# A change to a kernel

A Trainium2 kernel in Tile. Each change is traced through the code before it is run; then its result is given, and at the end why.

## The inputs

From the reference program:

~~~python
D_MODEL = 1024
BATCH = 1
SEQ = 512
DEPTH = 2
DEC_BATCH = 1
DEC_SEQ = 64
PAST_LEN = 1024
CHUNK = 64
Q_BLOCK = 128
LEFT_CHUNKS = 8
BAND_CHUNKS = LEFT_CHUNKS + 1
LEFT_CTX = LEFT_CHUNKS * CHUNK
REL_CLIP = 128
N_REL = 2 * REL_CLIP + 1
EPS = 1e-6
NEG = -1e30
ROPE_THETA = 10000.0
FORGET_BIAS_INIT = 3.0
A_HEADS = 8
A_Q_LORA = 256
A_KV_LORA = 128
A_NOPE = 64
A_ROPE = 32
A_V = 64
A_WIDTH = A_HEADS * A_V
A_SCALE = (A_NOPE + A_ROPE) ** -0.5
B_HEADS = 8
B_DIM = 64
B_WIDTH = B_HEADS * B_DIM
C_HEADS = 8
C_DIM = 64
C_WIDTH = C_HEADS * C_DIM
D_HEADS = 8
D_DIM = 64
D_WIDTH = D_HEADS * D_DIM
N_EVEN = (DEPTH + 1) // 2
N_ODD = DEPTH // 2
EVEN_SIZES = (A_Q_LORA, A_KV_LORA, A_ROPE, A_WIDTH, B_WIDTH, B_WIDTH, B_WIDTH, B_WIDTH)
EVEN_IN = A_Q_LORA + A_KV_LORA + A_ROPE + A_WIDTH + 4 * B_WIDTH
ODD_SIZES = (C_WIDTH, C_WIDTH, C_WIDTH, C_WIDTH, D_WIDTH, D_WIDTH, D_WIDTH, D_HEADS, D_WIDTH)
ODD_IN = 4 * C_WIDTH + 4 * D_WIDTH + D_HEADS
~~~

The reference program's inputs, by name, type and shape:

~~~text
x_prompt: float32 [1, 512, 1024]
x_sample: float32 [1, 64, 1024]
cache_mla_ckv: float32 [1, 1, 1024, 128]
cache_mla_krope: float32 [1, 1, 1024, 32]
cache_sb_k: float32 [1, 1, 1024, 8, 64]
cache_sb_v: float32 [1, 1, 1024, 8, 64]
cache_band_k: float32 [1, 1, 512, 8, 64]
cache_band_v: float32 [1, 1, 512, 8, 64]
cache_fox_k: float32 [1, 1, 1024, 8, 64]
cache_fox_v: float32 [1, 1, 1024, 8, 64]
cache_fox_logf: float32 [1, 1, 1024, 8]
norm_pre: float32 [2, 1024]
norm_post: float32 [2, 1024]
w_in_even: float32 [1, 1024, 2976]
a_q_norm: float32 [1, 256]
a_w_uq: float32 [1, 256, 8, 96]
a_kv_norm: float32 [1, 128]
a_w_uk: float32 [1, 128, 8, 64]
a_w_uv: float32 [1, 128, 8, 64]
w_out_even: float32 [1, 1024, 1024]
w_in_odd: float32 [1, 1024, 4104]
c_rel_bias: float32 [1, 8, 257]
d_forget_bias: float32 [1, 8]
w_out_odd: float32 [1, 1024, 1024]
~~~

## The kernel

This version passes the check below. Parts that the changes do not touch are left out, as marked.

~~~python
from contextlib import ExitStack
import numpy as np
import concourse.bass as bass
import concourse.tile as tile
from concourse import mybir
from concourse.masks import make_identity
from concourse._compat import with_exitstack
F32 = mybir.dt.float32
F32R = mybir.dt.float32r
BF16 = mybir.dt.bfloat16
AF = mybir.ActivationFunctionType
ALU = mybir.AluOpType
AX = mybir.AxisListType
P = 128
D = 1024
KT = D // P
S = 512
NT = S // P
DS = 64
TT = S + DS
PAST = 1024
H = 8
NPAIR = H // 2
CL = 512
EPS = 1e-6
BIG = 1e30
# ... lines 27 to 29 left out
def f32(ap):
    return ap.bitcast(F32)
@with_exitstack
def kernel_body(ctx: ExitStack, tc: tile.TileContext, a: dict, o: dict):
    nc = tc.nc
    pool = lambda name, bufs=1, **kw: ctx.enter_context(tc.tile_pool(name=name, bufs=bufs, **kw))
    cp = pool("consts")
    wp = pool("weights")
    bp = pool("big")
    pp = pool("psum", space=bass.MemoryType.PSUM)
    dp = pool("dram", space=bass.MemoryType.DRAM)
    rings = {}
    cnt = [0]
    def nm(s):
        cnt[0] += 1
        return f"{s}_{cnt[0]}"
    def open_pool(**bufs):
        st = ExitStack()
        p = st.enter_context(tc.tile_pool(name=nm("rings"), bufs=1))
        for tag, n in bufs.items():
            rings[tag] = (p, n)
        return st, p
    def ring(shape, dt, tag, name=None):
        p, n = rings[tag]
# ... lines 54 to 65 stand in the diff
    v3 = lambda ap: ap.rearrange("p (a b) -> p a b", a=2)
    nc.scalar.preload_act_table_set("natural_log_exp_and_others")
    ident = cp.tile([P, P], F32, name="ident")
    make_identity(nc, ident)
    identb = cp.tile([P, P], BF16, name="identb")
    nc.vector.tensor_copy(out=identb, in_=ident)
    def tri_mask(name, val, base, n=P, rows=P):
        m = cp.tile([P, n], BF16, name=name)
        nc.gpsimd.memset(m, 0.0)
        for r0 in range(0, P, rows):
            nc.gpsimd.affine_select(
                out=m[r0:r0 + rows], in_=m[r0:r0 + rows], pattern=[[-1, n]],
                compare_op=ALU.is_ge, fill=val, base=base, channel_multiplier=1)
# ... lines 79 to 82 left out
    m_foxs = tri_mask("m_foxs", BIG, 0, n=DS, rows=DS)
    m_chk = cp.tile([P, P], BF16, name="m_chk")
    nc.gpsimd.memset(m_chk, 0.0)
    nc.gpsimd.memset(m_chk[0:64, 64:128], BIG)
    mhalf = cp.tile([P, 1], F32, name="mhalf")
    nc.gpsimd.memset(mhalf, -0.5)
    PT = []
    for hq in range(2):
        PT.append([cp.tile([P, 2 * hq + 2, 256], F32R, name=f"pt{hq}{x}") for x in "hl"])
# ... lines 92 to 94 left out
    def w_split(src, shape):
        raw = wp.tile(shape, F32, name=nm("wraw"), tag="wraw", bufs=2)
        hi = wp.tile(shape, F32R, name=nm("whi"), tag="whi", bufs=4)
        lo = wp.tile(shape, F32R, name=nm("wlo"), tag="wlo", bufs=4)
        nc.sync.dma_start(raw, src)
        nc.scalar.copy(hi, raw)
# ... lines 101 to 142 left out
    def tm_chunk(src, n, hT, hsT, prompt_cb, sdst, order=range(NT)):
        np_ = src.shape[0]
        kp = KT // np_
        ws = [w_split(src[i], [P, kp, n]) for i in range(np_)]
        for t in order:
            ps = psA()
            for k in range(KT):
                hi, lo = ws[k // kp]
                for m, (x, w) in enumerate(((0, hi), (0, lo), (1, hi))):
                    nc.tensor.matmul(ps[:, :n], hT[:, k, x, t * P:(t + 1) * P], w[:, k % kp, :],
                                     start=(k == 0 and m == 0), stop=(k == KT - 1 and m == 2))
            prompt_cb(t, ps)
        ps = psA()
        for k in range(KT):
            for m, w in enumerate(ws[k // kp]):
                nc.tensor.matmul(ps[:, :n], hsT[:, k, :], w[:, k % kp, :],
                                 start=(k == 0 and m == 0), stop=(k == KT - 1 and m == 1))
        nc.scalar.copy(sdst, ps[DS:P, :n])
# ... lines 161 to 163 left out
    def new_mech(pool, name):
        m = Mech()
        m.qbh, m.qbl = (pool.tile([P, NPAIR, P], F32R, name=name + x) for x in ("qbh", "qbl"))
        m.ks = pool.tile([P, NPAIR, DS], F32, name=name + "ks")
# ... lines 168 to 172 left out
    def qk_pair(m, p, wq, wk, qs, hT, kdst, ksdst):
        pair = Mech()
        pair.qq = [Rr([P, S]), Rr([P, S])]
        sides = [(slice(64 * s, 64 * s + 64), slice(64 - 64 * s, 128 - 64 * s)) for s in range(2)]
        def q_cb(ps, c0, c1):
            cs = slice(c0, c0 + 256)
            for s, (me, ot) in enumerate(sides):
                q = pair.qq[s]
                nc.scalar.activation(q[me, cs], ps[me, :256], AF.Copy, scale=qs)
                nc.vector.scalar_tensor_tensor(out=q[ot, cs], in0=ps[me, :256], scalar=qs, in1=f32(q[me, cs]),
                                               op0=ALU.mult, op1=ALU.subtract)
                if c1 == TT:
                    sm = slice(256, 256 + DS)
                    nc.scalar.activation(m.qbh[me, p, me], ps[me, sm], AF.Copy, scale=qs)
# ... lines 187 to 193 stand in the diff
            cs = slice(c0, c0 + 256)
            nc.scalar.copy(kf[:, cs], ps[:, :256])
            if c1 == TT:
                nc.vector.tensor_copy(out=m.ks[:, p], in_=ps[:, 256:256 + DS])
            for s, (me, ot) in enumerate(sides):
                k = pair.kk[s]
                nc.vector.tensor_copy(out=k[me, cs], in_=kf[me, cs])
                nc.sync.dma_start(f32(k[ot, cs]), f32(k[me, cs]))
                nc.gpsimd.tensor_sub(pair.kl[me, cs], kf[me, cs], f32(k[me, cs]))
        ws_tile(wk, hT, k_cb)
# ... lines 204 to 216 stand in the diff
    def put_v(dst, src):
        s4 = src.rearrange("p (a s d) -> p a s d", s=2, d=64)
        d4 = dst.rearrange("p a (s d) -> p a s d", s=4)[:, :, ::3, :]
        nc.vector.tensor_copy(out=d4, in_=s4)
        nc.vector.tensor_sub(dst[:, :, 64:192].rearrange("p a (s d) -> p a s d", s=2), s4, f32(d4))
# ... lines 222 to 228 stand in the diff
            put_v(m.v[c, t], vf)
        tm_chunk(w, 256, hT, hsT, cb, m.vn[:, cs])
    def head_out(m, p, s, score, post, tmp, banks=(psS, psS)):
        po = psU()
        for hq, (ph, pl) in enumerate(PT):
            for i in (2 * hq, 2 * hq + 1):
# ... lines 235 to 238 left out
                t = psT()
                for j in range(i + 1):
                    nc.tensor.transpose(t[:, j * P:(j + 1) * P], w[:, j * P:(j + 1) * P], ident)
                tv = t[:, :n].rearrange("p (a b) -> p a b", b=P)
                at = slice(i % 2 * P, (i % 2 + 1) * P)
                nc.scalar.copy(ph[:, :i + 1, at], tv)
                nc.vector.tensor_sub(pl[:, :i + 1, at], tv, f32(ph[:, :i + 1, at]))
            for j in range(2 * hq + 2):
                for x in (ph, pl):
                    nc.tensor.matmul(po[:, hq * 256:(hq + 1) * 256], m.v[p // 2, j][:, p % 2, s * P:(s + 1) * P], x[:, j, :],
                                     start=(j == 0 and x is ph), stop=(j == 2 * hq + 1 and x is pl))
        me, ot = slice(64 * s, 64 * s + 64), slice(64 - 64 * s, 128 - 64 * s)
        nc.scalar.activation(tmp[me], po[ot], AF.Copy, scale=gsc[0])
# ... lines 252 to 258 stand in the diff
    def qk_score(pair, s, mask):
        me = slice(64 * s, 64 * s + 64)
        def score(i, n, ps):
            q = slice(i * P, (i + 1) * P)
            w = max(n, 256)
            nc.tensor.matmul(ps[:, :w], pair.qq[s][:, q], pair.kk[s][:, :w], start=True, stop=False)
            nc.tensor.matmul(ps[:, :w], pair.qq[s][me, q], pair.kl[me, :w], start=False, stop=(mask is None))
            if mask is not None:
                nc.tensor.matmul(ps[:, n - P:n], identb, mask, start=False, stop=True)
        return score
    def softmax_tail(src, n, mn, w, eng):
        sm = St([P, 1])
        nc.scalar.activation(w[:, :n], src, AF.Exp, bias=mn, scale=-1.0, accum_out=sm)
# ... lines 272 to 275 left out
    def stick(ps, ab, carry=None, keep=False):
# ... lines 277 to 289 left out
    def chunks_of(ncached):
        out, k = [], 0
        step = 384 if ncached == PAST else 256
# ... lines 293 to 297 left out
    def s_pt(w, wd):
        nb, rest = wd // P, wd % P
# ... lines 300 to 304 left out
        ph, pl = ring([P, 384], F32R, "sP"), ring([P, 384], F32R, "sP")
        for r, c0, c1 in ((P, 0, nb * P),) + (((rest, nb * P, (nb + 1) * P),) if rest else ()):
            nc.scalar.copy(ph[:r, c0:c1], t[:r, c0:c1])
            nc.vector.tensor_sub(pl[:r, c0:c1], t[:r, c0:c1], f32(ph[:r, c0:c1]))
        return ph, pl
    def s_pv(po, ph, pl, vt, vnew, wd, first, last):
        nb, rest = wd // P, wd % P
# ... lines 312 to 320 left out
    def s_keys(kdram, c, new=None):
        k0, wd, nw = c
        raw = ring([P, 384], F32, "kraw")
        nc.sync.dma_start(raw[:, :wd], kdram[:, k0:k0 + wd])
        w = wd
        if nw and new is not None:
            nc.gpsimd.tensor_copy(out=raw[:, wd:wd + nw], in_=new)
            w += nw
        kh, kl = ring([P, 384], F32R, "sK"), ring([P, 384], F32R, "sK")
        nc.scalar.copy(kh[:, :w], raw[:, :w])
        nc.gpsimd.tensor_sub(kl[:, :w], raw[:, :w], f32(kh[:, :w]))
        return kh, kl
    def s_vals(vdram, c, new=None):
        k0, wd, nw = c
        b0, nb = k0 // P, wd // P
        raw = ring([P, 3, P], F32, "vraw")
        nc.sync.dma_start(raw[:, :nb], vdram[:, b0:b0 + nb])
        v = ring([P, 3, 256], F32R, "vs")
        if new is None:
            nc.scalar.copy(v[:, :nb, 0:P], raw[:, :nb])
            nc.vector.tensor_sub(v[:, :nb, P:256], raw[:, :nb], f32(v[:, :nb, 0:P]))
            return v
        for dst, src in ((v[:, :nb], raw[:, :nb]),) + (((v[:DS, nb:nb + 1], new.unsqueeze(1)),) if nw else ()):
            src = src.rearrange("p a (s d) -> p a s d", s=2)
            hi = dst.rearrange("p a (s d) -> p a s d", s=4)[:, :, ::3, :]
# ... lines 346 to 359 stand in the diff
        for n, c in enumerate(ck):
            ps = psS()
            x = ring([P, 384], F32, "sx")
            score(n, c, ps, x, mn3[:, n:n + 1])
            xs.append(x)
        mn = St([P, 1])
        nc.vector.tensor_reduce(out=mn, in_=mn3[:, :len(ck)], axis=AX.X, op=ALU.min)
        po = psX()
        for n, (x, c) in enumerate(zip(xs, ck)):
            w = c[1] + c[2]
            nc.scalar.activation(x[:, :w], x[:, :w], AF.Exp, bias=mn, scale=-1.0, accum_out=sm3[:, n:n + 1])
# ... lines 371 to 379 left out
    def least(ps, w, x, mn):
        nc.vector.tensor_scalar(out=x[:, :w], in0=ps[:, :w], scalar1=1.0, scalar2=None, op0=ALU.mult,
                                op1=ALU.min, accum_out=mn)
    def s_fold(po, rs):
        sat = ring([P, P], F32, "sat")
        tm = ring([P, P], F32, "sat", "lo")
        for s in range(2):
            me = slice(64 * s, 64 * s + 64)
            hi, lo = (0, 64) if s == 0 else (192, 128)
            if rs is None:
                nc.scalar.copy(tm[me, :64], po[me, lo:lo + 64])
                nc.vector.tensor_add(sat[:DS, me], po[me, hi:hi + 64], tm[me, :64])
            else:
                nc.scalar.activation(tm[me, :64], po[me, lo:lo + 64], AF.Copy, scale=rs[me])
                nc.vector.scalar_tensor_tensor(out=sat[:DS, me], in0=po[me, hi:hi + 64], scalar=rs[me],
# ... lines 395 to 401 stand in the diff
    gates = [None] * 8
    gsc = [1.0]
    def gate_tile(src, hT, ft, raw):
        g = bp.tile([P, TT], F32, name=nm("g"), tag=f"g{ft}", bufs=1)
        gates[ft] = g
# ... lines 407 to 413 stand in the diff
                nc.scalar.activation(tv, ps[:, :n], AF.Abs)
                nc.scalar.activation(tv, tv, AF.Exp, scale=-1.0)
                nc.scalar.activation(tv, tv, AF.Ln, bias=1.0)
                nc.vector.scalar_tensor_tensor(out=tv, in0=gv, scalar=0.0, in1=tv, op0=ALU.min, op1=ALU.subtract)
                nc.scalar.activation(tv, tv, AF.Exp)
                nc.gpsimd.tensor_mul(gv, gv, tv)
            else:
                nc.scalar.activation(tv, ps[:, :n], AF.Tanh, scale=0.5)
                nc.vector.scalar_tensor_tensor(out=gv, in0=tv, scalar=1.0, in1=ps[:, :n], op0=ALU.add, op1=ALU.mult)
        ws_tile(src, hT, cb)
    def mix_and_out(l, xsrc, sink):
        mT = bp.tile([P, KT, 2, TT], F32R, name=nm("mT"), tag="hT", bufs=1)
        msT = bp.tile([P, KT, P], F32R, name=nm("msT"), tag="hsT", bufs=1)
        for ft in range(8):
            g = gates[ft]
            nc.scalar.copy(mT[:, ft, 0, :S], g[:, :S])
            nc.vector.tensor_sub(mT[:, ft, 1, :S], g[:, :S], f32(mT[:, ft, 0, :S]))
            nc.gpsimd.tensor_copy(out=msT[:, ft, :DS], in_=g[:, S:TT])
            nc.gpsimd.tensor_sub(msT[:, ft, DS:P], g[:, S:TT], f32(msT[:, ft, :DS]))
        npost = ring([P, D], F32, "npost")
        nc.sync.dma_start(npost, bcast(a["norm_post"][l:l + 1, :], D))
        m = [ring([P, D], F32, "m") for _ in range(NT + 1)]
        ss = [St([P, 4], "ss") for _ in range(NT + 1)]
        def finish(t, rows):
# ... lines 438 to 440 left out
            x = ring([P, D], F32, "x")
# ... lines 442 to 446 left out
        for c in range(4):
            cs = slice(c * 256, (c + 1) * 256)
            def square(t, src, rows):
                j = ring([P, 512], F32, "jk")
                nc.scalar.activation(j[:rows, :256], src, AF.Square, accum_out=ss[t][:rows, c:c + 1])
                if c == 3:
                    finish(t, rows)
            def cb(t, ps):
                nc.vector.tensor_copy(out=m[t][:, cs], in_=ps[:, :256])
                square(t, ps[:, :256], P)
            tm_chunk(a["w_out"][l, c], 256, mT, msT, cb, m[NT][:DS, cs])
            square(NT, m[NT][:DS, cs], DS)
    def new_hT():
        return (bp.tile([P, KT, 2, TT], F32R, name=nm("hT"), tag="hT", bufs=1),
                bp.tile([P, KT, P], F32R, name=nm("hsT"), tag="hsT", bufs=1))
    st_l0, l0 = open_pool()
# ... lines 463 to 469 stand in the diff
    npre = ring([P, D], F32, "npre")
    nc.scalar.dma_start(npre, bcast(a["norm_pre"][0:1, :], D))
    for t in range(NT + 1):
        rows = P if t < NT else DS
        x = ring([P, D], F32, "x")
        nc.sync.dma_start(x[:rows], a["x_prompt"][t * P:(t + 1) * P] if t < NT else a["x_sample"])
# ... lines 476 to 484 stand in the diff
        d = ap.ap[-1]
        return bass.AP(ap.tensor, ap.offset + 16 * d[0], list(ap.ap[:-1]) + [(-16 * d[0], 2), (d[0], 16)])
    def c0_norm(t, x, rows):
        for c0, c1 in ((0, 256), (256, 384)):
            ss = St([P, 1])
            jk = Fr([P, 256], "jk")
            nc.scalar.activation(jk[:rows, :c1 - c0], x[:, c0:c1], AF.Square, accum_out=ss[:rows])
            r = rstd_of(ss[:rows], c1 - c0, rows)
            nc.vector.scalar_tensor_tensor(out=lat[:rows, t, c0:c1], in0=x[:, c0:c1], scalar=r[:rows],
                                           in1=nrm[:rows, c0:c1], op0=ALU.mult, op1=ALU.mult)
        t1 = Fr([P, 2, 32], "kr")
        nc.vector.tensor_mul(t1[:rows, 0], x[:, 384:416], rope[:rows, t, 0])
        nc.vector.tensor_mul(v3(t1[:rows, 1]), swap_halves(x[:, 384:416]), v3(rope[:rows, t, 1]))
        nc.gpsimd.tensor_add(lat[:rows, t, 384:416], t1[:rows, 0], t1[:rows, 1])
    def c0_prompt(t, ps):
# ... lines 500 to 506 stand in the diff
    nc.sync.dma_start(o["s_kr"], lat[:DS, NT, 384:416])
    def sb_post(i, n, ps):
        ab = Fr([P, 512], "ab")
        stick(ps[:, :n], ab[:, :n])
        return ab
    def sb_qk(p):
        return qk_pair(sb, p, a["ws"][2 * p], a["ws"][2 * p + 1], 0.125, hT, o["p_sbk"], o["s_sbk"])
    def sb_pair(p, pair):
        pair_out(sb, p, lambda s, tmp: head_out(sb, p, s, qk_score(pair, s, m_sb), sb_post, tmp), gates[4 + p])
    def sb_sample(p):
        po = psX()
        ck = chunks_of(PAST)
        carry = None
        for n, c in enumerate(reversed(ck)):
            k0, wd, new = c
            kc = s_keys(a["sb_kT"][p], c, sb.ks[:, p])
            vt = s_vals(a["sb_v"][p], c, sb.vn[:, p * P:(p + 1) * P])
            ps = psS()
            s_score(sb, p, kc, m_sbs, ps, wd, new)
            ab = ring([P, 384], F32, "sx")
            w = wd + new
            carry = stick(ps[:, :w], ab[:, :w], carry, n < len(ck) - 1)
            ph, pl = s_pt(ab, w)
            s_pv(po, ph, pl, vt, s_new(vt, c) if new else None, w, n == 0, n == len(ck) - 1)
        s_gate(s_fold(po, None), gates[4 + p])
# ... lines 532 to 544 stand in the diff
    arena = bp.tile([P, KT * 2 * TT], F32R, name="arena", tag="hT", bufs=1)
    used = [0]
    def part(n):
        used[0] += n
        assert used[0] <= KT * 2 * TT
# ... lines 550 to 552 left out
    KH, KL = [part(S), part(S)], [part(S), part(S)]
    wukh, wukl = part(512), part(512)
    QLh, QLl = part(512), part(512)
    KS = part(PAST + DS)
    QR = part(512)
    arena2 = bp.tile([P, KT * P], F32R, name="arena2", tag="hsT", bufs=1)
# ... lines 559 to 561 left out
    qr3 = arena2[:, 608:992].rearrange("p (h r) -> p h r", h=4)
    for t in range(NT + 1):
        rows = P if t < NT else DS
        tp = psT().rearrange("p (a b) -> p a b", a=4)
        for k in range(3):
            nc.tensor.transpose(tp[:, k, :rows], lat[:rows, t, k * P:(k + 1) * P], ident[:rows, :rows])
        if t < NT:
            nc.tensor.transpose(tp[:32, 3, :rows], lat[:rows, t, 384:416], ident[:rows, :rows])
        cs = slice(t * P, t * P + rows)
        nc.scalar.copy(CTh[:, :, cs], tp[:, :3, :rows])
        nc.vector.tensor_sub(CTl[:, :, cs], tp[:, :3, :rows], f32(CTh[:, :, cs]))
        if t < NT:
            nc.scalar.copy(KH[0][64:96, cs], tp[:32, 3, :rows])
            nc.vector.tensor_sub(KL[0][64:96, cs], tp[:32, 3, :rows], f32(KH[0][64:96, cs]))
    for x in (KH, KL):
# ... lines 577 to 582 stand in the diff
    nc.scalar.copy(wukh, wkr)
    nc.gpsimd.tensor_sub(wukl, wkr, f32(wukh))
    mla = Mech()
    mla.v = {}
    wvh, wvl = Rr([P, 512]), Rr([P, 512])
    nc.scalar.copy(wvh, wuv)
    nc.gpsimd.tensor_sub(wvl, wuv, f32(wvh))
    for t in range(NT):
        ps = psT()
        ts_ = slice(t * P, (t + 1) * P)
# ... lines 593 to 599 stand in the diff
    def mla_post(i, n, ps):
        mn = St([P, 1])
        nc.vector.tensor_reduce(out=mn, in_=ps[:, :n], axis=AX.X, op=ALU.min)
        return softmax_tail(ps[:, :n], n, mn, Fr([P, 512], "p"), nc.vector)
    def rope_q(dst, src, t, rows, nh):
        t1, t2 = Fr([P, nh, 32], "rq"), Fr([P, nh, 32], "rq")
        xs = src[:, :, 64:96]
        c = rope[:rows, t, 2].unsqueeze(1).broadcast_to([rows, nh, 32])
        sn = rope[:rows, t, 3]
        sn = bass.AP(sn.tensor, sn.offset, [sn.ap[0], (0, nh), (16, 2), (1, 16)])
# ... lines 610 to 632 stand in the diff
            for m, (x, y) in enumerate(((QH, KH[s]), (QH, KL[s]), (QL, KH[s]))):
# ... lines 634 to 700 stand in the diff
    nc.vector.tensor_sub(kr3[:DS, 64:96], krs, f32(kr3[:DS, 0:32]))
    for c0 in range(0, PAST, 512):
        raw = Fr([P, 512], "krr")
        for r in range(3):
            nc.sync.dma_start(raw[32 * r:32 * r + 32, :], a["mla_krT"][:, c0:c0 + 512])
        lo = Rr([P, 512], "krl")
        nc.scalar.copy(KS[:64, c0:c0 + 512], raw[:64])
        nc.scalar.copy(lo[64:96], raw[64:96])
        nc.vector.tensor_sub(KS[64:96, c0:c0 + 512], raw[64:96], f32(lo[64:96]))
    t = psT()
    nc.tensor.transpose(t[:96, :DS], f32(kr3)[:DS], ident[:DS, :DS])
# ... lines 712 to 718 stand in the diff
            w = wd + new
            kh, kl = s_keys(a["mla_ckvT"], c)
            if new:
                nc.gpsimd.tensor_copy(out=kh[:, wd:w], in_=f32(CTh[:, 2, S:TT]))
                nc.gpsimd.tensor_copy(out=kl[:, wd:w], in_=f32(CTl[:, 2, S:TT]))
            for m, (q, k) in enumerate(((QLh, kh), (QLh, kl), (QLl, kh))):
                nc.tensor.matmul(ps[:, :w], q[:, qc], k[:, :w], start=(m == 0), stop=False)
            nc.tensor.matmul(ps[:, :w], QR[:96, qc], KS[:96, k0:k0 + w], start=False, stop=True)
            least(ps, w, x, mn)
        po, rs = s_soft(p, chunks_of(PAST), score, lambda c: s_vals(a["mla_ckv"], c), lambda vt, c: CVn[:DS])
# ... lines 729 to 744 stand in the diff
    st_w, _ = open_pool(m=5, npost=1, npre=1, x=3, jk=2)
    npre1 = ring([P, D], F32, "npre")
    nc.sync.dma_start(npre1, bcast(a["norm_pre"][1:2, :], D))
    ys = []
    def sink0(t, y, rows):
# ... lines 750 to 752 left out
    mix_and_out(0, lambda t: a["x_prompt"][t * P:(t + 1) * P] if t < NT else a["x_sample"], sink0)
    hT, hsT = new_hT()
    for t, y, rows in ys:
        put_hT(y, rows, t * P, hT, hsT)
    st_w.close()
    gsc[0] = 0.5
    st_l1, l1 = open_pool()
    band, fox = new_mech(l1, "band"), new_mech(l1, "fox")
    fb = l1.tile([P, H], F32, name="fb")
# ... lines 762 to 769 stand in the diff
    def rel_rows(dst, h, off, n):
        nc.sync.dma_start(dst[:, :n], bass.AP(rel.tensor, rel.offset + h * PADF + off, [[1, dst.shape[0]], [1, n]]))
    def band_bias(h):
        T = ring([P, S], F32, "T")
        rel_rows(T, h, 0, S)
        nc.gpsimd.tensor_scalar(out=T, in0=T, scalar1=-1.0, scalar2=0.0, op0=ALU.mult, op1=ALU.add)
        nc.gpsimd.memset(T[0:64, 0:64], BIG)
        return T
    def biased(ps, n, b, x, mn):
        nc.vector.tensor_tensor_reduce(out=x, in0=ps, in1=b, scale=1.0, scalar=3e38, op0=ALU.add, op1=ALU.min,
                                       accum_out=mn)
    def bias_post(bias):
        def post(i, n, ps):
            mn = St([P, 1])
            x = Fr([P, S], "x")
            biased(ps[:, :n], n, bias(n), x[:, :n], mn)
            return softmax_tail(x[:, :n], n, mn, x, nc.vector)
        return post
# ... lines 788 to 796 stand in the diff
        def score(n, c, ps, x, mn):
            k0, wd, new = c
            w = wd + new
            s_score(band, p, s_keys(a["band_kT"][p], c, band.ks[:, p]), None, ps, wd, new)
            T = ring([P, S], F32, "T")
            for s in range(2):
                rel_rows(T[64 * s:64 * s + 64], 2 * p + s, 64 + TT - k0 - w, w)
            nc.gpsimd.tensor_scalar(out=T[:, :w], in0=T[:, :w], scalar1=-1.0, scalar2=0.0, op0=ALU.mult, op1=ALU.add)
            biased(ps[:, :w], w, T[:, :w][:, ::-1], x[:, :w], mn)
        po, rs = s_soft(p, chunks_of(CL), score,
                        lambda c: s_vals(a["band_v"][p], c, band.vn[:, p * P:(p + 1) * P]), s_new)
        s_gate(s_fold(po, rs), gates[p])
# ... lines 809 to 833 stand in the diff
    nc.sync.dma_start(o["s_foxv"], fox.vn)
    lff = lf.rearrange("p t h -> p (t h)")
    NF = (NT + 1) * H
    e, u, w = (l1.tile([P, NF], F32, name=x) for x in ("lf_e", "lf_u", "lf_w"))
    nc.scalar.activation(e, lff, AF.Abs)
# ... lines 839 to 841 left out
    nc.vector.tensor_sub(e, e, w)
    nc.vector.reciprocal(w, u)
    nc.vector.tensor_mul(e, e, w)
    nc.scalar.activation(u, u, AF.Ln)
    nc.vector.tensor_add(u, u, e)
# ... lines 847 to 872 stand in the diff
    t = psT()
# ... lines 874 to 917 stand in the diff
    def sink1(t, y, rows):
        nc.sync.dma_start(o["y_p"][t * P:(t + 1) * P] if t < NT else o["y_s"], y[:rows])
    mix_and_out(1, lambda t: x1[t * P:(t + 1) * P] if t < NT else x1[S:TT], sink1)
    st_w.close()
def _constants():
    half = 16
    inv = (np.float32(10000.0) ** (-np.arange(half, dtype=np.float32) / np.float32(half))).astype(np.float32)
    pos = np.zeros((P, NT + 1), np.float32)
    pos[:, :NT] = np.arange(S, dtype=np.float32).reshape(NT, P).T
    pos[:DS, NT] = PAST + np.arange(DS, dtype=np.float32)
# ... lines 928 to 931 left out
def _layout(x):
# ... lines 933 to 935 left out
    def tm(w, c0, n, parts=2):
        return w[:, c0:c0 + n].reshape(parts, KT // parts, P, n).transpose(0, 2, 1, 3)
    cols = []
    for p in range(4):
        cols += [(we, 928 + p * P), (we, 1440 + p * P)]
    cols += [(we, 2464 + p * P) for p in range(4)] + [(we, 416 + p * P) for p in range(4)]
    for b in (0, 2048):
        for p in range(4):
            cols += [(wo, b + p * P), (wo, b + 512 + p * P)]
    cols += [(wo, 1536 + p * P) for p in range(4)] + [(wo, 3592 + p * P) for p in range(4)]
    def kT(c):
        n = c.shape[2]
        return c[0, 0].reshape(n, NPAIR, P).transpose(1, 2, 0)
    def vp(c):
        n = c.shape[2]
        return c[0, 0].reshape(n // P, P, NPAIR, P).transpose(2, 1, 0, 3)
    rb = x["c_rel_bias"][0][:, 1:]
    L = {
# ... lines 954 to 957 left out
        "ws": np.stack([ws(w, c) for w, c in cols]),
# ... lines 959 to 1003 left out
    for i, (name, shape) in enumerate(_OUTS):
# ... lines 1005 to 1017 left out
~~~

## The check

Each version is built for the chip and then run in the instruction-level simulator with its race detector on. The run must end, and the outputs must be finite and agree with the reference within bounds. A version can fail by a data race, a semaphore race, a deadlock, NaN or inf, wrong values, a read of memory that it has not written, or a refusal by the build. The simulator fills memory that was never written with NaN and refuses most reads of bytes that still belong to an earlier tile. Tile gives a tile its slot at its first write; tiles of one tag take their slots in the order in which the code first writes them, while other ready work may be reordered; a deadlock over slots is found when the kernel is built.

## Change 1, to the kernel above

~~~diff
--- before.py
+++ after.py
@@ -54,12 +54,14 @@
         return p.tile(shape, dt, name=nm(name or tag), tag=tag, bufs=n)
     def Fr(shape, name="f"):
         return ring(shape, F32, "F", name)
+    def Er(shape, name="e"):
+        return ring(shape, F32, "E", name)
     def Rr(shape, name="r"):
         return ring(shape, F32R, "R", name)
     def V2(shape, dt, name="v"):
         return ring(shape, dt, "V2", name)
     def St(shape, name="st"):
-        return cp.tile(shape, F32, name=nm(name), tag="st", bufs=32)
+        return cp.tile(shape, F32, name=nm(name), tag="st", bufs=24)
     def bank(tag, bufs):
         return lambda: pp.tile([P, 512], F32, name=nm("ps" + tag), tag=tag, bufs=bufs)
     psA, psS, psT, psU, psX = bank("A", 2), bank("S", 2), bank("T", 2), bank("U", 1), bank("X", 1)
@@ -187,7 +189,7 @@
                     nc.vector.scalar_tensor_tensor(out=m.qbl[me, p, me], in0=ps[me, sm], scalar=qs,
                                                    in1=f32(m.qbh[me, p, me]), op0=ALU.mult, op1=ALU.subtract)
         ws_tile(wq, hT, q_cb)
-        kf = Fr([P, S], "kf")
+        kf = Er([P, S], "kf")
         pair.kk = [Rr([P, S]), Rr([P, S])]
         pair.kl = Rr([P, S])
         def k_cb(ps, c0, c1):
@@ -204,13 +206,13 @@
         t = psT().rearrange("p (a b) -> p a b", a=4)
         for i in range(NT):
             nc.tensor.transpose(t[:, i, :], kf[:, i * P:(i + 1) * P], ident)
-        kout = Fr([P, NT, P], "kout")
+        kout = Er([P, NT, P], "kout")
         nc.scalar.copy(kout, t)
         c = slice(p * P, (p + 1) * P)
         nc.sync.dma_start(kdst.rearrange("(t p) c -> p t c", p=P)[:, :, c], kout)
         t = psT()
         nc.tensor.transpose(t[:DS, :P], m.ks[:, p], ident)
-        kos = Fr([P, P], "kos")
+        kos = Er([P, P], "kos")
         nc.scalar.copy(kos[:DS], t[:DS, :P])
         nc.sync.dma_start(ksdst[:, c], kos[:DS])
         return pair
@@ -222,7 +224,7 @@
     def v_chunk(m, c, w, hT, hsT, vout):
         cs = slice(c * 256, (c + 1) * 256)
         def cb(t, ps):
-            vf = Fr([P, 256], "vf")
+            vf = Er([P, 256], "vf")
             nc.scalar.copy(vf, ps[:, :256])
             nc.sync.dma_start(vout[t * P:(t + 1) * P, cs], vf)
             m.v[c, t] = V2([P, 2, 256], F32R)
@@ -252,7 +254,7 @@
         nc.vector.scalar_tensor_tensor(out=tmp[me], in0=po[me], scalar=gsc[0], in1=tmp[me],
                                        op0=ALU.mult, op1=ALU.add)
     def pair_out(m, p, head, g):
-        tmp = Fr([P, S], "oT")
+        tmp = Er([P, S], "oT")
         for s in range(2):
             head(s, tmp)
         nc.gpsimd.tensor_mul(g[:, :S], g[:, :S], tmp)
@@ -346,14 +348,14 @@
             nc.scalar.copy(hi, src)
             nc.vector.tensor_sub(dst[:, :, 64:192].rearrange("p a (s d) -> p a s d", s=2), src, f32(hi))
         return v
-    def s_score(m, p, kc, mask, ps, wd, new, stop=True):
+    def s_score(m, p, kc, mask, ps, wd, new):
         kh, kl = kc
         w = wd + new
         masked = new and mask is not None
         for n, (q, k) in enumerate(((m.qbh, kh), (m.qbh, kl), (m.qbl, kh))):
-            nc.tensor.matmul(ps[:, :w], q[:, p, :], k[:, :w], start=(n == 0), stop=(n == 2 and stop and not masked))
+            nc.tensor.matmul(ps[:, :w], q[:, p, :], k[:, :w], start=(n == 0), stop=(n == 2 and not masked))
         if masked:
-            nc.tensor.matmul(ps[:, wd:w], identb, mask, start=False, stop=stop)
+            nc.tensor.matmul(ps[:, wd:w], identb, mask, start=False, stop=True)
     def s_soft(p, ck, score, vals, vnew):
         mn3, sm3 = St([P, 4]), St([P, 4])
         xs = []
@@ -395,7 +397,7 @@
                                                in1=tm[me, :64], op0=ALU.mult, op1=ALU.add)
         return sat
     def s_gate(sat, g):
-        t = psX()
+        t = psT()
         nc.tensor.transpose(t[:, :DS], sat[:DS], ident[:DS, :DS])
         nc.vector.scalar_tensor_tensor(out=g[:, S:TT], in0=t[:, :DS], scalar=gsc[0], in1=g[:, S:TT],
                                        op0=ALU.mult, op1=ALU.mult)
@@ -407,7 +409,7 @@
         def cb(ps, c0, c1):
             n = c1 - c0
             gv = g[:, c0:c1]
-            th = Fr([P, 320], "th")
+            th = Er([P, 320], "th")
             tv = th[:, :n]
             if raw:
                 nc.scalar.copy(gv, ps[:, :n])
@@ -463,7 +465,6 @@
     lat = l0.tile([P, NT + 1, 416], F32, name="lat")
     rope = l0.tile([P, NT + 1, 4, 32], F32, name="rope_sb")
     sb = new_mech(l0, "sb")
-    wuv = l0.tile([P, 512], F32, name="wuv")
     qf = l0.tile([DS, H, 96], F32, name="qf")
     hT, hsT = new_hT()
     st_h, _ = open_pool(x=5, jk=2, npre=1)
@@ -476,9 +477,9 @@
         put_h(x, rows, npre)
         put_hT(x, rows, t * P, hT, hsT)
     st_h.close()
-    st_r, _ = open_pool(F=6, R=9, V2=8, qs=4, sx=4, kraw=1, vraw=1, sK=2, sP=2, vs=1, sat=2)
+    st_r, _ = open_pool(F=4, E=5, R=10, V2=8, sx=4, kraw=1, vraw=1, sK=2, sP=2, vs=1, sat=2)
     nc.scalar.dma_start(rope, a["rope"])
-    nrm = Fr([P, 384], "nrm")
+    nrm = Er([P, 384], "nrm")
     nc.scalar.dma_start(nrm[:, :256], bcast(a["a_q_norm"], 256))
     nc.scalar.dma_start(nrm[:, 256:], bcast(a["a_kv_norm"], 128))
     def swap_halves(ap):
@@ -500,7 +501,7 @@
         c0_norm(t, ps[:, :416], P)
         nc.sync.dma_start(o["p_ckv"][t * P:(t + 1) * P], lat[:, t, 256:384])
         nc.sync.dma_start(o["p_kr"][t * P:(t + 1) * P], lat[:, t, 384:416])
-    low = Fr([P, 416], "low")
+    low = Er([P, 416], "low")
     tm_chunk(a["w_c0"], 416, hT, hsT, c0_prompt, low[:DS])
     c0_norm(NT, low[:DS], DS)
     nc.sync.dma_start(o["s_ckv"], lat[:DS, NT, 256:384])
@@ -532,13 +533,13 @@
     pr = sb_qk(0)
     v_chunk(sb, 0, a["w_vb"][0], hT, hsT, o["p_sbv"])
     for p in range(NPAIR):
+        nxt = sb_qk(p + 1) if p < 3 else None
+        if p == 1:
+            v_chunk(sb, 1, a["w_vb"][1], hT, hsT, o["p_sbv"])
         gate_tile(a["ws"][8 + p], hT, 4 + p, True)
         sb_sample(p)
         sb_pair(p, pr)
-        if p == 1:
-            v_chunk(sb, 1, a["w_vb"][1], hT, hsT, o["p_sbv"])
-        if p < 3:
-            pr = sb_qk(p + 1)
+        pr = nxt
     nc.sync.dma_start(o["s_sbv"], sb.vn)
     for p in range(NPAIR):
         gate_tile(a["ws"][12 + p], hT, p, True)
@@ -577,6 +578,7 @@
         nc.gpsimd.tensor_copy(out=x[1][64:96], in_=f32(x[0][64:96]))
     nc.gpsimd.tensor_copy(out=csT[:, :, :DS], in_=f32(CTh[:, :2, S:TT]))
     nc.gpsimd.tensor_copy(out=csT[:, :, DS:P], in_=f32(CTl[:, :2, S:TT]))
+    wuv = ring([P, 512], F32, "R", "wuv")
     nc.sync.dma_start(wuv, a["w_uv"])
     wkr = Fr([P, 512], "wkr")
     nc.sync.dma_start(wkr, a["w_uk"])
@@ -593,7 +595,7 @@
         for n, (c, w) in enumerate(((CTh, wvh), (CTh, wvl), (CTl, wvh))):
             nc.tensor.matmul(ps, c[:, 2, ts_], w, start=(n == 0), stop=(n == 2))
         for c in range(2):
-            vf = Fr([P, 256], "vf")
+            vf = Er([P, 256], "vf")
             nc.scalar.copy(vf, ps[:, c * 256:(c + 1) * 256])
             mla.v[c, t] = V2([P, 2, 256], F32R)
             put_v(mla.v[c, t], vf)
@@ -610,23 +612,29 @@
         nc.vector.tensor_mul(t1[:rows], xs, c)
         nc.vector.tensor_mul(t2[:rows].rearrange("p h (a b) -> p h a b", a=2), swap_halves(xs), sn)
         nc.gpsimd.tensor_add(dst[:, :, 64:96], t1[:rows], t2[:rows])
-    def mla_keys(p):
+    def mla_prep(h):
+        st = h % 2
         kp = psT()
-        hs = slice(p * P, (p + 1) * P)
+        hs = slice(h * 64, (h + 1) * 64)
         for n, (w, c) in enumerate(((wukh, CTh), (wukh, CTl), (wukl, CTh))):
-            nc.tensor.matmul(kp, w[:, hs], c[:, 2, :S], start=(n == 0), stop=(n == 2))
-        for s in range(2):
-            me = slice(64 * s, 64 * s + 64)
-            nc.scalar.copy(KH[s][:64], kp[me])
-            nc.vector.tensor_sub(KL[s][:64], kp[me], f32(KH[s][:64]))
-    def mla_head(hh, qt, p, s, tmp):
-        h = 2 * p + s
+            nc.tensor.matmul(kp[:64], w[:, hs], c[:, 2, :S], start=(n == 0), stop=(n == 2))
+        nc.scalar.copy(KH[st][:64], kp[:64])
+        nc.vector.tensor_sub(KL[st][:64], kp[:64], f32(KH[st][:64]))
         QH, QL = Rr([P, S]), Rr([P, S])
         tp = psT()
         for t in range(NT):
-            nc.tensor.transpose(tp[:96, t * P:(t + 1) * P], qt[t][:, h - 4 * hh, :], ident)
+            nc.tensor.transpose(tp[:96, t * P:(t + 1) * P], qt[h // 4][t][:, h % 4, :], ident)
         nc.scalar.copy(QH[:96], tp[:96])
         nc.vector.tensor_sub(QL[:96], tp[:96], f32(QH[:96]))
+        return QH, QL
+    def mla_head(p, s, tmp):
+        h = 2 * p + s
+        if h == 3:
+            qt[1] = mla_queries(1)
+            mla_squeries(1)
+        if h + 1 < H:
+            ready[h + 1] = mla_prep(h + 1)
+        QH, QL = ready.pop(h)
         def score(i, n, ps):
             q = slice(i * P, (i + 1) * P)
             w = max(n, 256)
@@ -634,67 +642,65 @@
                 nc.tensor.matmul(ps[:, :w], x[:96, q], y[:96, :w], start=(m == 0), stop=False)
             nc.tensor.matmul(ps[:, n - P:n], identb, m_chk, start=False, stop=True)
         head_out(mla, p, s, score, mla_post, tmp, (psS, psA))
-    for hh in range(2):
+    def mla_queries(hh):
         wqh, wql = w_split(a["w_uq"][hh], [P, 2, 384])
         qt = []
         for t in range(NT):
-            ps = psT()
+            ps = psA()
             ts_ = slice(t * P, (t + 1) * P)
             n = 0
             for k in range(2):
                 for c, w in ((CTh, wqh), (CTh, wql), (CTl, wqh)):
                     nc.tensor.matmul(ps[:, :384], c[:, k, ts_], w[:, k, :], start=(n == 0), stop=(n == 5))
                     n += 1
-            qs = ring([P, 4, 96], F32, "qs")
+            qs = Er([P, 4, 96], "qs")
             pv = ps[:, :384].rearrange("p (h r) -> p h r", h=4)
             nc.scalar.activation(qs[:, :, :64], pv[:, :, :64], AF.Copy, scale=-A_SCALE)
             rope_q(qs, pv, t, P, 4)
             qt.append(qs)
-        ps = psT()
+        ps = psA()
         n = 0
         for k in range(2):
             for w in (wqh, wql):
                 nc.tensor.matmul(ps[:, :384], csT[:, k, :], w[:, k, :], start=(n == 0), stop=(n == 3))
                 n += 1
-        low = Fr([P, 384], "low")
+        low = Er([P, 384], "low")
         nc.scalar.copy(low[:DS], ps[DS:P, :384])
         nc.vector.tensor_add(low[:DS], ps[:DS, :384], low[:DS])
         lv = low[:DS].rearrange("p (h r) -> p h r", h=4)
         nc.scalar.activation(qf[:, 4 * hh:4 * hh + 4, :64], lv[:, :, :64], AF.Copy, scale=-A_SCALE)
         rope_q(qf[:, 4 * hh:4 * hh + 4], lv, NT, DS, 4)
-        for p in (2 * hh, 2 * hh + 1):
-            mla_keys(p)
-            pair_out(mla, p, lambda s, tmp: mla_head(hh, qt, p, s, tmp), gates[p])
-    qn = Fr([P, H, 64], "qn")
-    nc.gpsimd.tensor_copy(out=qn[:DS], in_=qf[:, :, :64])
-    qnf = qn.rearrange("p h d -> p (h d)")
-    t = psT()
-    for p in range(NPAIR):
-        nc.tensor.transpose(t[:, p * DS:(p + 1) * DS], qnf[:DS, p * P:(p + 1) * P], ident[:DS, :DS])
-    qnT = Fr([P, NPAIR * DS], "qnT")
-    nc.scalar.copy(qnT, t[:, :NPAIR * DS])
-    wukT = Fr([P, NPAIR, P], "wukT")
+        return qt
+    wukT = ring([P, NPAIR, P], F32, "R", "wukT")
     nc.sync.dma_start(wukT, a["w_ukT"])
-    for s in range(2):
+    def mla_squeries(hh):
+        qn = ring([P, 4, 64], F32, "sx", "qn")
+        nc.gpsimd.tensor_copy(out=qn[:DS], in_=qf[:, 4 * hh:4 * hh + 4, :64])
+        qnf = qn.rearrange("p h d -> p (h d)")
         t = psT()
-        me = slice(64 * s, 64 * s + 64)
-        for p in range(NPAIR):
-            nc.tensor.matmul(t[:, p * DS:(p + 1) * DS], wukT[me, p, :], qnT[me, p * DS:(p + 1) * DS],
-                             start=True, stop=True)
-        tv = t[:, :NPAIR * DS].rearrange("p (a b) -> p a b", a=NPAIR)
-        qh, ql = (x.rearrange("p (a s b) -> p a s b", a=NPAIR, s=2)[:, :, s, :] for x in (QLh, QLl))
-        nc.scalar.copy(qh, tv)
-        nc.vector.tensor_sub(ql, tv, f32(qh))
-    t = psT()
-    for hh in range(2):
+        for p in range(2):
+            nc.tensor.transpose(t[:, p * DS:(p + 1) * DS], qnf[:DS, p * P:(p + 1) * P], ident[:DS, :DS])
+        qnT = ring([P, P], F32, "sx", "qnT")
+        nc.scalar.copy(qnT, t[:, :P])
+        for s in range(2):
+            t = psT()
+            me = slice(64 * s, 64 * s + 64)
+            for p in range(2):
+                nc.tensor.matmul(t[:, p * DS:(p + 1) * DS], wukT[me, 2 * hh + p, :], qnT[me, p * DS:(p + 1) * DS],
+                                 start=True, stop=True)
+            tv = v3(t[:, :P])
+            qh, ql = (x[:, hh * 256:(hh + 1) * 256].rearrange("p (a s b) -> p a s b", a=2, s=2)[:, :, s, :]
+                      for x in (QLh, QLl))
+            nc.scalar.copy(qh, tv)
+            nc.vector.tensor_sub(ql, tv, f32(qh))
         qh4 = qf[:, 4 * hh:4 * hh + 4, 64:96]
         nc.scalar.copy(qr3[:DS, :, 0:32], qh4)
         nc.scalar.copy(qr3[:DS, :, 64:96], qh4)
         nc.vector.tensor_sub(qr3[:DS, :, 32:64], qh4, f32(qr3[:DS, :, 0:32]))
+        t = psT()
         for h in range(4):
-            c = (4 * hh + h) * DS
-            nc.tensor.transpose(t[:96, c:c + DS], f32(qr3)[:DS, h, :], ident[:DS, :DS])
-    nc.scalar.copy(QR[:96], t[:96])
+            nc.tensor.transpose(t[:96, h * DS:(h + 1) * DS], f32(qr3)[:DS, h, :], ident[:DS, :DS])
+        nc.scalar.copy(QR[:96, hh * 256:(hh + 1) * 256], t[:96, :256])
     krs = lat[:DS, NT, 384:416]
     nc.vector.tensor_copy(out=kr3[:DS, 0:32], in_=krs)
     nc.vector.tensor_copy(out=kr3[:DS, 32:64], in_=krs)
@@ -712,7 +718,7 @@
     nc.scalar.copy(KS[:96, PAST:], t[:96, :DS])
     nc.scalar.copy(CVn[:DS, :P], lat[:DS, NT, 256:384])
     nc.vector.tensor_sub(CVn[:DS, P:], lat[:DS, NT, 256:384], f32(CVn[:DS, :P]))
-    for p in range(NPAIR):
+    def mla_sample(p):
         qc = slice(p * P, (p + 1) * P)
         def score(n, c, ps, x, mn):
             k0, wd, new = c
@@ -729,16 +735,22 @@
         la, tm = ring([P, P], F32, "sat"), ring([P, P], F32, "sat")
         nc.scalar.activation(tm, po[:, P:256], AF.Copy, scale=rs)
         nc.vector.scalar_tensor_tensor(out=la, in0=po[:, :P], scalar=rs, in1=tm, op0=ALU.mult, op1=ALU.add)
-        t = psX()
+        t = psT()
         nc.tensor.transpose(t[:, :P], la, ident)
         laT = ring([P, P], F32, "sat")
         nc.scalar.copy(laT, t[:, :P])
-        t = psX()
+        t = psT()
         nc.tensor.matmul(t[:, :P], wuv[:, qc], laT, start=True, stop=True)
         for s in range(2):
             me = slice(64 * s, 64 * s + 64)
             nc.vector.scalar_tensor_tensor(out=gates[p][me, S:TT], in0=t[me, me], scalar=gsc[0],
                                            in1=gates[p][me, S:TT], op0=ALU.mult, op1=ALU.mult)
+    qt = {0: mla_queries(0)}
+    ready = {0: mla_prep(0)}
+    mla_squeries(0)
+    for p in range(NPAIR):
+        mla_sample(p)
+        pair_out(mla, p, lambda s, tmp: mla_head(p, s, tmp), gates[p])
     st_r.close()
     st_l0.close()
     x1 = dp.tile([TT, D], F32, name="x1")
@@ -762,8 +774,7 @@
     nc.scalar.dma_start(fb, bcast(a["d_forget_bias"], H))
     lf = l1.tile([P, NT + 1, H], F32, name="lf")
     nc.gpsimd.memset(lf, 0.0)
-    sel = l1.tile([40, H * P], F32R, name="sel")
-    st_r, _ = open_pool(F=6, R=8, V2=8, T=2, sx=4, kraw=1, vraw=1, sK=2, sP=2, vs=1, sat=2)
+    st_r, _ = open_pool(F=4, E=4, R=10, V2=8, T=3, sx=4, kraw=1, vraw=1, sK=2, sP=2, vs=1, sat=2)
     nc.sync.dma_start(o["s_bandk"][:CL - DS], a["band_k"][DS:])
     nc.sync.dma_start(o["s_bandv"][:CL - DS], a["band_vn"][DS:])
     rel = a["relb"]
@@ -788,9 +799,13 @@
     def band_qk(p):
         return qk_pair(band, p, a["ws"][16 + 2 * p], a["ws"][17 + 2 * p], -0.125, hT, o["p_bandk"],
                        o["s_bandk"][CL - DS:])
+    biases = {}
     def band_pair(p, pair):
         def head(s, tmp):
-            T = band_bias(2 * p + s)
+            for h in range(2 * p + s, min(2 * p + s + 2, H)):
+                if h not in biases:
+                    biases[h] = band_bias(h)
+            T = biases[2 * p + s]
             head_out(band, p, s, qk_score(pair, s, None), bias_post(lambda n: T[:, :n][:, ::-1]), tmp)
         pair_out(band, p, head, gates[p])
     def band_sample(p):
@@ -809,25 +824,25 @@
     pr = band_qk(0)
     v_chunk(band, 0, a["w_vc"][0], hT, hsT, o["p_bandv"])
     for p in range(NPAIR):
+        nxt = band_qk(p + 1) if p < 3 else None
+        if p == 1:
+            v_chunk(band, 1, a["w_vc"][1], hT, hsT, o["p_bandv"])
         gate_tile(a["ws"][32 + p], hT, p, False)
         band_sample(p)
         band_pair(p, pr)
-        if p == 1:
-            v_chunk(band, 1, a["w_vc"][1], hT, hsT, o["p_bandv"])
-        if p < 3:
-            pr = band_qk(p + 1)
+        pr = nxt
     nc.sync.dma_start(o["s_bandv"][CL - DS:], band.vn)
     for p in range(NPAIR):
         gate_tile(a["ws"][36 + p], hT, 4 + p, False)
     v_chunk(fox, 0, a["w_vd0"], hT, hsT, o["p_foxv"])
     def vf_prompt(t, ps):
-        vf = Fr([P, 256], "vf")
+        vf = Er([P, 256], "vf")
         nc.scalar.copy(vf, ps[:, :256])
         nc.vector.tensor_add(lf[:, t], ps[:, 256:264], fb)
         nc.sync.dma_start(o["p_foxv"][t * P:(t + 1) * P, 256:], vf)
         fox.v[1, t] = V2([P, 2, 256], F32R)
         put_v(fox.v[1, t], vf)
-    low = Fr([P, 264], "low")
+    low = Er([P, 264], "low")
     tm_chunk(a["w_vd1"], 264, hT, hsT, vf_prompt, low[:DS])
     nc.vector.tensor_copy(out=fox.vn[:, 256:], in_=low[:DS, :256])
     nc.vector.tensor_add(lf[:DS, NT], low[:DS, 256:264], fb[:DS])
@@ -847,26 +862,24 @@
     nc.vector.scalar_tensor_tensor(out=lff, in0=lff, scalar=0.0, in1=u, op0=ALU.min, op1=ALU.subtract)
     nc.sync.dma_start(o["p_logf"].rearrange("(t p) h -> p t h", p=P), lf[:, :NT])
     nc.sync.dma_start(o["s_logf"], lf[:DS, NT])
-    def running(parts, n, name):
-        hl = l1.tile([40, n], F32R, name=name)
-        nc.gpsimd.memset(f32(hl), 0.0)
+    def running(parts, dst):
         carry, k = 0.0, 0
         for c, w in parts:
             nc.vector.tensor_tensor_scan(out=c[:H, :w], data0=c[:H, :w], data1=c[:H, :w], initial=carry,
                                          op0=ALU.add, op1=ALU.bypass)
-            nc.vector.tensor_copy(out=hl[:H, k:k + w], in_=c[:H, :w])
-            nc.vector.tensor_sub(hl[32:32 + H, k:k + w], c[:H, :w], f32(hl[:H, k:k + w]))
+            nc.sync.dma_start(dst[:, k:k + w], c[:H, :w])
             carry, k = c[:H, w - 1:w], k + w
-        return hl
+    cum_p = dp.tile([H, S], F32, name="cum_p")
+    cum_s = dp.tile([H, PAST + DS], F32, name="cum_s")
     t = psT()
     for i in range(NT):
         nc.tensor.transpose(t[:H, i * P:(i + 1) * P], lf[:, i, :], ident)
-    c = Fr([P, S], "cum")
+    c = Er([P, S], "cum")
     nc.scalar.copy(c[:H], t[:H])
-    cum_p = running([(c, S)], S, "cum_p")
+    running([(c, S)], cum_p)
     cs = []
     for k in range(3):
-        c = Fr([P, 384], "cum")
+        c = Er([P, 384], "cum")
         w = min(384, PAST - k * 384)
         nc.sync.dma_start(c[:H, :w], a["fox_lfT"][:, k * 384:k * 384 + w])
         cs.append((c, w))
@@ -874,44 +887,40 @@
     nc.tensor.transpose(t[:H, :DS], lf[:DS, NT, :], ident[:DS, :DS])
     nc.scalar.copy(cs[2][0][:H, 256:256 + DS], t[:H, :DS])
     cs[2] = (cs[2][0], 256 + DS)
-    cum_s = running(cs, PAST + DS, "cum_s")
-    for hf in range(2):
-        one = Fr([40, 4, P], "one")
-        nc.gpsimd.memset(one, 0.0)
-        for r in (0, 32):
-            nc.gpsimd.memset(one[r:r + H], 1.0)
-            nc.gpsimd.affine_select(out=one[r:r + H], in_=one[r:r + H], pattern=[[-1, 4], [0, P]],
-                                    compare_op=ALU.is_equal, fill=0.0, base=-4 * hf, channel_multiplier=1)
-        nc.scalar.copy(sel[:, hf * 512:(hf + 1) * 512], one.rearrange("p h m -> p (h m)"))
-    def spread(cols, hl, k0, n):
-        t = psT()
-        nc.tensor.matmul(t[:, :n], sel[:, cols], hl[:, k0:k0 + n], start=True, stop=True)
-        b = ring([P, S], F32, "T")
-        nc.scalar.copy(b[:, :n], t[:, :n])
-        return b
+    running(cs, cum_s)
+    def spread(dst, src, h, k0, n):
+        row = src[h:h + 1, k0:k0 + n]
+        nc.sync.dma_start(dst[:, :n], bass.AP(row.tensor, row.offset, [[0, dst.shape[0]], [1, n]]))
     def fox_qk(p):
         return qk_pair(fox, p, a["ws"][24 + 2 * p], a["ws"][25 + 2 * p], -0.125, hT, o["p_foxk"], o["s_foxk"])
+    sums = {}
     def fox_pair(p, pair):
         def head(s, tmp):
-            h = 2 * p + s
-            b = spread(slice(h * P, (h + 1) * P), cum_p, 0, S)
+            for h in range(2 * p + s, min(2 * p + s + 2, H)):
+                if h not in sums:
+                    sums[h] = ring([P, S], F32, "T")
+                    spread(sums[h], cum_p, h, 0, S)
+            b = sums[2 * p + s]
             head_out(fox, p, s, qk_score(pair, s, m_fox), bias_post(lambda n: b[:, :n]), tmp)
         pair_out(fox, p, head, gates[4 + p])
     def fox_sample(p):
         def score(n, c, ps, x, mn):
             k0, wd, new = c
             w = wd + new
-            s_score(fox, p, s_keys(a["fox_kT"][p], c, fox.ks[:, p]), m_foxs, ps, wd, new, False)
-            nc.tensor.matmul(ps[:, :w], sel[:, 2 * p * P + 64:2 * p * P + 192], cum_s[:, k0:k0 + w],
-                             start=False, stop=True)
-            least(ps, w, x, mn)
+            T = ring([P, S], F32, "T")
+            for s in range(2):
+                spread(T[64 * s:64 * s + 64], cum_s, 2 * p + s, k0, w)
+            s_score(fox, p, s_keys(a["fox_kT"][p], c, fox.ks[:, p]), m_foxs, ps, wd, new)
+            biased(ps[:, :w], w, T[:, :w], x[:, :w], mn)
         po, rs = s_soft(p, chunks_of(PAST), score,
                         lambda c: s_vals(a["fox_v"][p], c, fox.vn[:, p * P:(p + 1) * P]), s_new)
         s_gate(s_fold(po, rs), gates[4 + p])
+    pr = fox_qk(0)
     for p in range(NPAIR):
-        pr = fox_qk(p)
+        nxt = fox_qk(p + 1) if p < 3 else None
         fox_sample(p)
         fox_pair(p, pr)
+        pr = nxt
     st_r.close()
     st_l1.close()
     st_w, _ = open_pool(m=5, npost=1, x=3, jk=2)
~~~

### Trace

1. The hunks in diff order.
   - Ring helpers: adds `Er` (tag "E"); `St` goes from 32 to 24 slots.
   - `qk_pair`, `v_chunk`, `pair_out`, `gate_tile`: `kf`, `kout`, `kos`, `vf`, `tmp`, `th` move from tag F to tag E.
   - `s_score`: loses `stop`. `s_gate`: PSUM tile moves from tag X to tag T.
   - Layer 0 pools: `wuv` leaves `l0`; F=4, E=5, R=10, no `qs`. `nrm` and `low` move to E.
   - sb loop: `sb_qk(p + 1)` and `v_chunk` 1 are hoisted before pair p.
   - `wuv` and `wukT` take R slots. MLA `vf` moves to E.
   - `mla_keys` becomes the per-head `mla_prep`; `mla_queries` uses psA and puts four `qs` and a `low` in E; `mla_squeries` uses sx and psT; `mla_sample` uses psT.
   - The MLA driver interleaves samples, heads and, at h == 3, the second half's queries.
   - Layer 1 pools: F=4, E=4, R=10, T=3, no `sel`. The band loop is hoisted and its biases are prefetched.
   - Fox: cumulative sums go to DRAM and are broadcast back by DMA; the loop is hoisted.

2. Space. An F, E, R or T slot is 512 fp32, 2048 bytes per partition. Layer 0: F+E is 9 against 6 (+6144), R is 10 against 9 (+2048), `qs` gives back 4 × 1536 = 6144, and `wuv` gives back 2048. The net is 0. Layer 1: F+E is 8 against 6 (+4096), R +2 (+4096), T +1 (+2048), which is +10240. Removed are `sel` at 4096, `cum_p` at 2048 and `cum_s` at 1088 × 4 = 4352, which is 10496. Neither layer's total grows, so this closes.

3. R slots in the hoisted sb loop. A pair writes `qq` (2), `kk` (2) and `kl` (1), which is 5. At p = 0, pair 0 and `nxt` hold 10 of 10. At p = 1, `sb_qk(2)` waits for pair 0, whose last readers are in `sb_pair(0)`, earlier in the code and independent of pair 2. At p = 3 `nxt` is None. V2: `v_chunk` 1 brings `sb.v` to 8 of 8 at p = 1. Both fit.

4. E slots in the c0 and sb parts. `nrm` and `low` coexist, 2 of 5. In `qk_pair`, `kf`, `kout` and `kos` reach 3. `tmp` is first written at the end of head s=0 and freed by the `tensor_mul` in `pair_out`; no E tile is created between its two heads in sb. This fits.

5. R in MLA. `wuv` and `wukT` hold 2, `wvh` and `wvl` are freed after the V loop, and two `(QH, QL)` pairs hold 4. The peak is below 10. KH/KL sets alternate by `st = h % 2`: `mla_prep(h + 1)` overwrites the set used by head h − 1, whose matmuls come earlier in the code, so Tile's tracked dependencies order it.

6. E in MLA, first half. `mla_queries(0)` writes four `qs` (held for `mla_prep(0..3)`) and then `low`: 4 + 1 = 5 of 5. `low`'s readers are the `tensor_add`, the `qf` activation and `rope_q`, all free to run, so `low` goes. Pair 0's `tmp` takes that slot: 4 + 1. It is freed after head 1. Pair 1's `tmp` is first written at the end of head 2, by `nc.scalar.activation(tmp[me], po[ot], ...)`.

7. E at h == 3. The code is:
   - `if h == 3: qt[1] = mla_queries(1); mla_squeries(1)`.
   - This runs inside `pair_out(mla, 1, ...)`, after `head(0, tmp)` and at the start of `head(1, tmp)`.
   
   The old four `qs` were last read by `mla_prep(3)`, called in head 2, so those four slots come back. `tmp` keeps one, because head 3 writes its other half and `tensor_mul(g[:, :S], g[:, :S], tmp)` reads it afterwards. The new `qs` take four: 1 + 4 = 5 of 5. Their readers are `mla_prep(4)` to `mla_prep(7)`, all later in the code. Then `low = Er([P, 384], "low")` with `nc.scalar.copy(low[:DS], ps[DS:P, :384])` wants a sixth slot.

8. Can a slot come free without `low`? Two ways exist.
   - A `qs` slot needs `mla_prep(4)`–`(7)`. Preps 5 to 7 are in heads 4 to 6, beyond head 3, and each `qs` is read by all four of them.
   - The `tmp` slot needs head 3's `head_out` and the multiply. Head 3's `QH, QL` came from `mla_prep(3)`, so its scores need nothing from `low`. Could head 3 then be moved ahead of the stalled copy?

9. Head 3's own tiles answer that. `mla_post` returns `softmax_tail(..., Fr([P, 512], "p"), ...)`, a tag F tile. Earlier in the code, `rope_q(qf[:, 4 * hh:4 * hh + 4], lv, NT, DS, 4)` makes `t1, t2 = Fr(...), Fr(...)`, first written by `nc.vector.tensor_mul(t1[:rows], xs, c)` where `xs` is a slice of `lv`, which is `low`. Tiles of one tag are first written in code order, so head 3's F tile follows those two, and they follow `low`.

   A second chain agrees. `mla_squeries(1)` writes psT from `qn`, copied from `qf`, which comes from `low`; head 3's `t = psT()` follows it in tag T's order.

   The cycle is: `low` waits for `tmp`'s slot; `tmp` waits for head 3's output; head 3 waits for its F and T tiles; those wait for `t1`/`t2` and the squeries' psT; those wait for `low`. More reordering of ready work does not break it. The lines left out of `head_out` (235 to 238) cannot remove the printed `psT` use or the `tmp` read.

10. Remaining places, briefly. Band T: at a pair's end one prefetched bias is live, the sample adds one at a time, then the next head adds another, at most 3 of 3. Fox `sums` follow the same count. Layer 1 E=4 never meets the four `qs`; `cs` holds three `cum` tiles after the prompt `c`, 4 of 4. `spread` reads DRAM tiles `cum_p` and `cum_s` that `running` fills by DMA over all of 0..511 and 0..1087, and Tile tracks DRAM tiles. `s_score` now closes the group itself for every caller. `least` remains for MLA. None of the layer 1 places is met before the slot cycle.

11. Weighing: the E count at h == 3 is six live tiles against five slots, and tag order in F and T makes the wait circular on every schedule. The forecast is a deadlock over slots, found when the kernel is built.

Verdict before the run: it deadlocks (chance of passing: 4 in 100).

### Result

The version deadlocked.

~~~text
DeadlockException: Deadlock detected!
Tile mT_1036_4959 (needed by I-4977, InstTensorCopy from kernel.py::431) is waiting for a slot of tag 'hT' of pool 'big' (bufs=1); all of that tag's slots are held by arena_3275.
Tile msT_1037_4960 (needed by I-4979, InstTensorCopy from kernel.py::433) is waiting for a slot of tag 'hsT' of pool 'big' (bufs=1); all of that tag's slots are held by arena2_3276.
Tile kraw_854_4330 (needed by I-4331, InstDMACopy from kernel.py::326) is waiting for a slot of tag 'kraw' of pool 'rings_46' (bufs=1); all of that tag's slots are held by kraw_849_4317.
Tile sK_850_4319 (needed by I-4321, InstTensorCopy from kernel.py::332) is waiting for a slot of tag 'sK' of pool 'rings_46' (bufs=2); all of that tag's slots are held by sK_845_4306, sK_846_4307.
Tile vraw_869_4387 (needed by I-4388, InstDMACopy from kernel.py::339) is waiting for a slot of tag 'vraw' of pool 'rings_46' (bufs=1); all of that tag's slots are held by vraw_864_4367.
Tile vs_865_4369 (needed by I-4370, InstTensorCopy from kernel.py::342) is waiting for a slot of tag 'vs' of pool 'rings_46' (bufs=1); all of that tag's slots are held by vs_860_4349.
Tile psA_834_4269 (needed by I-4270, InstMatmult from kernel.py::642) is waiting for a slot of tag 'A' of pool 'psum' (bufs=2); all of that tag's slots are held by psA_801_4155, psA_822_4228.
Tile low_802_4160 (needed by I-4161, InstTensorCopy from kernel.py::668) is waiting for a slot of tag 'E' of pool 'rings_46' (bufs=5); all of that tag's slots are held by oT_752_3988, qs_786_4106, qs_790_4120, qs_794_4134, qs_798_4148.
Tile whi_1082_5296 (needed by I-5299, InstTensorCopy from kernel.py::102) is waiting for a slot of tag 'whi' of pool 'weights' (bufs=4); all of that tag's slots are held by whi_1050_5006, whi_1053_5012, whi_1066_5151, whi_1069_5157.
[cut]
~~~

## Trying a fix

Step 7 of the trace found this fault: `low_802`, first written at line 668, waits for tag E with bufs=5, held by `oT_752` and four `qs` (786, 790, 794, 798). A repair can give `low` a slot that is not released by head 3; tag `sx`, `[P, 384]`, fits exactly.

~~~diff
--- before.py
+++ after.py
@@ -665,5 +665,5 @@
                 nc.tensor.matmul(ps[:, :384], csT[:, k, :], w[:, k, :], start=(n == 0), stop=(n == 3))
                 n += 1
-        low = Er([P, 384], "low")
+        low = ring([P, 384], F32, "sx", "low")
         nc.scalar.copy(low[:DS], ps[DS:P, :384])
         nc.vector.tensor_add(low[:DS], ps[:DS, :384], low[:DS])
~~~

At h == 3 tag E now needs one `oT` and four `qs`, five of five. The `sx` ring has four slots; the samples before it finish with theirs independently of `low`, which then leaves through `rope_q` before sample 2 needs three. Space is unchanged, since both shapes hold 384 fp32. The remaining risk is a second fault in the DRAM broadcast or in the T count of layer 1, which this deadlock could have hidden. Chance of passing: 76 in 100.

The patched version passed the check.

The run confirms that `low` in tag `sx` breaks the cycle and that the space, the `T` count and the DRAM broadcast pass the check; the patched version was not run on a chip. The patch cures the fault. It gives up a little freedom: `low` now shares four slots with the samples' `x`. That a sample takes three rests on the left-out `chunks_of`. `E=6` would also hold six tiles, its space untested.

## Why change 1 failed

The deciding rule is the stated one of Tile: a tile gets its slot at its first write, and tiles of one tag are first written in code order, so a wait in one tag can hold back ready work in others. In the starting kernel the code of the query loop ran before `pair_out`, with `qs` in its own ring, so in code order `low` was not written between a `tmp`'s first write and its last read.

On a chip. The build stops while the instructions are being ordered, so no program exists and nothing reaches a chip.

The trace in hindsight. Step 7 decided it with its count of six tiles against five slots, and it holds. Steps 8 and 9 closed the two ways out, through later preps and through head 3, and they hold too.

Step 9 did not list the `psA` link: head 3's score takes its banks from `(psS, psA)`, and the message shows psA_834 waiting on psA_801 and psA_822, so tag A is likely a further edge of the same cycle.

The patched version, which changes only `low`, settles the open counts of steps 2, 3, 5 and 10 for the check: space, R, V2, T and the E ring of layer 1.

To carry over. When work that allocates from a ring is moved between the first write and the last read of another tile of that ring, count every live tile of the tag at that point, and check whether the tile that must be freed depends, through data or through the order of a tag, on the one that waits.
